# A change to a kernel

A Trainium2 kernel in raw Bass. Each change is traced through the code before it is run; then its result is given, and at the end why.

## The inputs

From the reference program:

~~~python
D_MODEL = 1024
BATCH = 1
SEQ = 1024
DEPTH = 1
DEC_BATCH = 8
DEC_SEQ = 1
PAST_LEN = 1024
PAGE_SIZE = 128
GROUPS = ((128, 1), (512, 4), (2048, 16))
N_GROUPS = 3
HD_A = 64
H_G = D_MODEL // 256
A_QKV = N_GROUPS * 3 * H_G * HD_A
A_OUT = H_G * HD_A
Q_BLOCK = 128
ATTN_SCALE = HD_A ** -0.5
N_BUCKETS = 32
REL_MAX_DIST = 2048
HB = D_MODEL // 128
DK = 128
DV = 128
B_QK = HB * DK
B_V = HB * DV
CONV_W = 4
CONV_DIM = 2 * B_QK + B_V
CHUNK = 64
N_IN = A_QKV + CONV_DIM + B_V + 2 * HB + 2 * D_MODEL
SPLIT_IDX = [A_QKV, A_QKV + CONV_DIM, A_QKV + CONV_DIM + B_V, A_QKV + CONV_DIM + B_V + HB,
             A_QKV + CONV_DIM + B_V + 2 * HB, A_QKV + CONV_DIM + B_V + 2 * HB + D_MODEL]
D_FF = -(-8 * D_MODEL // (3 * 256)) * 256
EPS = 1e-6
kernel_name = "hybrid_dilated_attn_gated_deltanet_decode_step"
_drawn_inputs = setup_inputs
def setup_inputs(seed: int = 0) -> dict:
    key = jax.random.key(seed)
    ks = jax.random.split(key, 22)
    f32 = jnp.float32
    nrm = lambda k, shape: jax.random.normal(k, shape, f32)
    lens = [min(w, PAST_LEN) for (w, _) in GROUPS]
    dt = jnp.exp(jax.random.uniform(ks[12], (DEPTH, HB), f32, math.log(1e-3), math.log(1e-1)))
    return {
        'x_prompt': nrm(ks[0], (BATCH, SEQ, D_MODEL)),
        'x_sample': nrm(ks[1], (DEC_BATCH, DEC_SEQ, D_MODEL)),
        'cache_kv_w128': nrm(ks[2], (DEPTH, DEC_BATCH, lens[0], 2, H_G, HD_A)),
        'cache_kv_w512': nrm(ks[3], (DEPTH, DEC_BATCH, lens[1], 2, H_G, HD_A)),
        'cache_kv_w2048': nrm(ks[4], (DEPTH, DEC_BATCH, lens[2], 2, H_G, HD_A)),
        'state_delta': 0.1 * nrm(ks[5], (DEPTH, DEC_BATCH, HB, DK, DV)),
        'state_conv': nrm(ks[6], (DEPTH, DEC_BATCH, CONV_W - 1, CONV_DIM)),
        'rel_bias': 0.5 * nrm(ks[7], (N_BUCKETS, N_GROUPS * H_G)),
        'norm_pre_mix': 1.0 + 0.02 * nrm(ks[8], (DEPTH, D_MODEL)),
        'w_in': nrm(ks[9], (DEPTH, D_MODEL, N_IN)) * D_MODEL ** -0.5,
        'conv_w': nrm(ks[10], (DEPTH, CONV_W, CONV_DIM)) * CONV_W ** -0.5,
        'a_log': jnp.log(jax.random.uniform(ks[11], (DEPTH, HB), f32, 1.0, 16.0)),
        'dt_bias': dt + jnp.log(-jnp.expm1(-dt)),
        'norm_delta': 1.0 + 0.02 * nrm(ks[13], (DEPTH, DV)),
        'w_branch_a': nrm(ks[14], (DEPTH, A_OUT, D_MODEL)) * A_OUT ** -0.5,
        'w_branch_b': nrm(ks[15], (DEPTH, B_V, D_MODEL)) * B_V ** -0.5,
        'w_out': nrm(ks[16], (DEPTH, D_MODEL, D_MODEL)) * D_MODEL ** -0.5,
        'norm_post_mix': 1.0 + 0.02 * nrm(ks[17], (DEPTH, D_MODEL)),
        'norm_pre_ffn': 1.0 + 0.02 * nrm(ks[18], (DEPTH, D_MODEL)),
        'w_ffn_in': nrm(ks[19], (DEPTH, D_MODEL, 2 * D_FF)) * D_MODEL ** -0.5,
        'w_ffn_out': nrm(ks[20], (DEPTH, D_FF, D_MODEL)) * D_FF ** -0.5,
        'norm_post_ffn': 1.0 + 0.02 * nrm(ks[21], (DEPTH, D_MODEL)),
    }
def setup_inputs(seed=0):
    import zlib
    import numpy as np
    out = dict(_drawn_inputs(seed))
    spreads = {}
    factors = {'norm_delta': 3.446, 'norm_post_mix': 3.485, 'norm_pre_ffn': 3.508, 'norm_post_ffn': 4.752}
    for name, (base, spread) in spreads.items():
        noise = np.random.default_rng([zlib.crc32(name.encode()), seed]).standard_normal(out[name].shape)
        drawn = base * np.exp(spread * noise) if base else spread * noise
        out[name] = __import__('jax').numpy.asarray(drawn.astype(out[name].dtype))
    for name, factor in factors.items():
        out[name] = (out[name] * factor).astype(out[name].dtype)
    return out
~~~

## The kernel

This version passes the check below. Parts that the changes do not touch are left out, as marked.

~~~python
import math
from contextlib import ExitStack
import concourse.bass as bass
from concourse import mybir
FP = mybir.dt.float32
FR = mybir.dt.float32r
ACT = mybir.ActivationFunctionType
ALU = mybir.AluOpType
AX = mybir.AxisListType
P = 128
D = 1024
L = 1024
NS = 8
NT = L // P
T = L + NS
KT = D // P
NG, HA, HD = 3, 4, 64
HB, DK = 8, 128
LEVELS = 3
# ... lines 20 to 23 left out
G3 = T // 3
A_QKV = NG * 3 * HA * HD
CONV0 = A_QKV
Z0 = CONV0 + 3 * D
BA0 = Z0 + D
GATE0 = BA0 + 2 * HB
EPS = 1e-6
CS = 28
class Event:
    def __init__(self, sem, per=1, skip=0):
        self.sem, self.per, self.skip = sem, per, skip
# ... lines 35 to 37 left out
    def __init__(self, steps, done=(), lag=1):
        self.steps, self.done, self.lag = steps, done, lag
        self.need = next(steps, None)
    def upto(self, n):
        while self.need is not None and self.need <= n:
            self.need = next(self.steps, None)
    def slot(self, p):
        self.upto(self.done[p - self.lag] if p >= self.lag else 0)
# ... lines 46 to 49 left out
def build(nc, a, o):
    ctx = ExitStack()
    with ctx:
# ... lines 53 to 78 left out
        gate_scr = dram("gate_scr", (2, HB, P, T))
# ... lines 80 to 87 left out
        ident = sb(early, "ident", [P, P])
        norm_dv = sb(early, "norm_dv", [P, 1])
        conv_new = sb(early, "conv_new", [P, 24, 3 + NS])
        ident_ones = sb(early, "ones", [P, P])
        oaT = sb(early, "oaT", [P, 2, T])
        banks = [pb(ctx, f"bank{i}") for i in range(8)]
# ... lines 94 to 188 left out
        xs = a["x_sample"].rearrange("b s d -> (b s) d")
# ... lines 190 to 207 left out
        w_in = a["w_in"][0].rearrange("(k p) n -> p k n", p=P)
# ... lines 209 to 400 left out
                def inc(ins, name):
                    ins.then_inc(E[name].sem, 1)
                def wt(eng, name, g, k):
                    if E[name].at(g, k) > 0:
                        eng.wait_ge(E[name].sem, E[name].at(g, k))
# ... lines 406 to 737 left out
        def sample_attention_block():
            with ExitStack() as s, nc.Block() as block:
                merge_load, merge_exps, merge_turn, merge, merge_take = merge_steps(s)
                W5 = 2 * HA * HD
                R = NS * HA
# ... lines 743 to 895 left out
        def sample_delta_block():
            with ExitStack() as s, nc.Block() as block:
                U = HB * NS
# ... lines 899 to 927 left out
                    c.step(nc.vector.tensor_tensor(sq[:, 1], k_, k_, ALU.mult), "sq")
# ... lines 929 to 949 left out
                    c.step(nc.vector.tensor_tensor(vn[:], t1[:], beta, ALU.mult), "vn")
# ... lines 951 to 1163 left out
        def row_block(name, src_scr, nk, chunks, weight, norm_w, resid, out, next_norm=None):
# ... lines 1165 to 1167 left out
            with ExitStack() as s, nc.Block() as block:
# ... lines 1169 to 1295 left out
                def _(act):
# ... lines 1297 to 1306 left out
                    def finish(act, q, i, j, n):
# ... lines 1308 to 1319 left out
                        if q == chunks - 1:
# ... lines 1321 to 1333 left out
                            if next_norm is not None:
                                nc.scalar.activation(junk[:n], y[j][:n], ACT.Square,
                                                     accum_out=next_stat[:n, j, 0:1]).then_inc(next_stats[j], 1)
                                act.wait_ge(next_stats[j], 3 * i + 1)
                                nc.scalar.activation(next_stat[:n, j, 1:2], next_stat[:n, j, 0:1], ACT.Ln,
                                                     scale=1.0 / D, bias=stat[:n, j, 3:4]).then_inc(next_stats[j], 1)
                                act.wait_ge(next_stats[j], 3 * i + 2)
                                nc.scalar.activation(next_stat[:n, j, 2:3], next_stat[:n, j, 1:2], ACT.Exp,
                                                     scale=-0.5).then_inc(next_stats[j], 1)
                    def turn_in(act, i, j, n):
# ... lines 1344 to 1346 left out
                        for half in range(2):
                            src = banks[4 + 2 * j + half][:].rearrange("p (k c) -> p k c", k=4)[:, :, :n]
                            nc.scalar.activation(xT_hi[:, 4 * half:4 * half + 4, bass.ds((2 * i + j) * P, n)], src,
                                                 ACT.Copy).then_inc(next_hi[j], 1)
                    def split_weights(act, q):
                        for n in range(pieces):
# ... lines 1353 to 1357 left out
                            nc.scalar.activation(w_hi[:, n * kp:(n + 1) * kp], w_raw[m % slots][:], ACT.Copy).then_inc(w_hid, 1)
# ... lines 1359 to 1363 left out
                def _(v):
# ... lines 1365 to 1373 left out
                    def finish(v, q, i, j, n):
# ... lines 1375 to 1392 left out
                        nc.vector.tensor_tensor(y[j][:n], y[j][:n], xr[j][:n], ALU.add).then_inc(normed[j], 1)
# ... lines 1394 to 1402 left out
                    def turn_in(v, i, j, n):
                        if next_norm is None:
                            return
                        for half in range(2):
                            v.wait_ge(next_hi[j], 2 * i + half + 1)
                            src = banks[4 + 2 * j + half][:].rearrange("p (k c) -> p k c", k=4)[:, :, :n]
# ... lines 1409 to 1423 left out
        def constant_steps(s):
# ... lines 1425 to 1438 left out
            def take(v):
# ... lines 1440 to 1443 left out
                for b in range(2):
                    src = banks[3 + b][:, :12 * CS].rearrange("p (k c) -> p k c", c=CS)
# ... lines 1446 to 1457 left out
        pre = [sb(hs, f"pre{m}", [P, 3 + T]) for m in range(3)]
        def heads_block():
            s = hs
            w_raw = [sb(s, f"w_raw{j}", [P, KT, P]) for j in range(2)]
            w_hi = [sb(s, f"w_hi{j}", [P, KT, P], FR) for j in range(2)]
            w_lo = [sb(s, f"w_lo{j}", [P, KT, P], FR) for j in range(2)]
            qkv = [sb(s, f"qkv{m}", [P, T]) for m in range(3)]
            qc, kc, vc = qkv
            zs, tanh, z_half = sb(s, "zs", [P, T]), sb(s, "tanh", [P, T]), sb(s, "z_half", [P, T])
            F8 = [P, NT, P]
# ... lines 1468 to 1470 left out
            ot = k_tok
            ea = sb(s, "ea", F8); eq = sb(s, "eq", F8)
            sqb = sb(s, "sqb", [P, 4, P])
            w_t = sb(s, "w_t", F8); q_dec = sb(s, "q_dec", F8)
            col = sb(s, "col", [P, 10, NT])
            t_sb = [sb(s, f"t_sb{b}", [P, 4, P]) for b in range(2)]
            u_sb = [sb(s, f"u_sb{b}", [P, 4, P]) for b in range(2)]
            x_sb = [w_t[:, 4 * b:4 * b + 4] for b in range(2)]
            u_val = sb(s, "u_val", F8)
            qe = u_val[:].rearrange("p a b -> p (a b)")
            vnew = [sb(s, f"vnew{j}", [P, P]) for j in range(2)]
            state = [sb(s, f"state{j}", [P, P]) for j in range(2)]
            gate = [sb(s, f"gate{m}", [P, T]) for m in range(2)]
# ... lines 1484 to 1486 left out
            wld = [sem("w_loaded") for j in range(2)]
            whi = [ev("w_hi", 3, 1) for j in range(2)]
            wlo = [ev("w_lo", 3, 1) for j in range(2)]
            tile_done = [ev("tile_done", 3, 1) for j in range(2)]
            group = [ev("group", 6, 2) for g in range(2)]
            evac = [ev("evac", 6, 2) for g in range(3)]
# ... lines 1493 to 1517 stand in the diff
                    fill.finish()
                fill = Filler(project(eng, HB, HB - 1), done, lag)
                recur(eng, HB - 1, fill)
# ... lines 1521 to 1528 stand in the diff
            def inc(ins, name):
                ins.then_inc(E[name].sem, 1)
# ... lines 1531 to 1537 stand in the diff
                        for k in range(KT):
                            yield m * STEPS + g * KT + k + 1
                            if k == 0 and g == 0:
                                wait(pe, wlo[j], h, u + 1)
                            if k == 0:
                                wait(pe, evac[g], h, m)
                            last = passes(banks[g][:, :G3], w_hi[j][:, k], w_lo[j][:, k],
# ... lines 1545 to 1561 stand in the diff
                    if g < 2:
                        wait(act, group[g], h, m + 1)
# ... lines 1564 to 1642 stand in the diff
                            wait(v, conv, h, 7 * cm + 1 + 2 * k)
                            nc.vector.scalar_tensor_tensor(
# ... lines 1645 to 1662 stand in the diff
                u = base[:].rearrange("p (r q) -> p r q", r=SUB)
                for j in range(1, SUB - 1):
                    n = SUB - 1 - j
                    t = prod[:, :j * n].rearrange("p (m q) -> p m q", m=j)
                    if j > 1:
                        wt(eng, "bs", i, 2 * j - 2)
                    inc(ops.tensor_tensor(t, u[:, :j, j:j + 1].to_broadcast([NB * NT, j, n]),
                                          u[:, j:j + 1, j + 1:].to_broadcast([NB * NT, j, n]), ALU.mult), "bs")
                    wt(eng, "bs", i, 2 * j - 1)
                    inc(ops.tensor_tensor(u[:, :j, j + 1:], u[:, :j, j + 1:], t, ALU.add), "bs")
                inc(ops.memset(base[:, 0:SUB * SUB:SUB + 1], 1.0), "bs")
            def base_to(sp, i):
                wait(sp, E["an"], i, 2)
                for b in range(NB):
                    r = slice(SUB * b, SUB * b + SUB)
                    sp.dma_start(base_scr[0, b].rearrange("c r q -> r c q"), ea[r, :, r]).then_inc(base_put, 16)
                sp.wait_ge(base_put, NB * 16 * i + NB * 16)
                sp.dma_start(base[:], base_scr[0].rearrange("b c r q -> (b c) (r q)")).then_inc(base_out, 16)
            def base_from(sp, i):
                wait(sp, E["bs"], i, 2 * (SUB - 2) + 1)
                sp.dma_start(base_scr[1].rearrange("b c r q -> (b c) (r q)"), base[:]).then_inc(base_got, 16)
                sp.wait_ge(base_got, 16 * i + 16)
                for b in range(NB):
                    r = slice(SUB * b, SUB * b + SUB)
                    sp.dma_start(ub[r, :, r], base_scr[1, b].rearrange("c r q -> r c q")).then_inc(base_in, 16)
            def recur_pe(pe, i, fill):
                wt(pe, "ob", i, 0)
                for n, (src, b, need) in enumerate(((1, 0, 2), (1, 1, None), (0, 0, 1), (0, 1, None),
                                                    (2, 0, 3), (2, 1, None))):
                    if need:
                        pe.wait_ge(silu.sem, silu.at(i, need))
                    if n == 5:
                        wt(pe, "k_ev", i, 1)
                    for p in range(4):
                        c = (4 * b + p) * P
                        last = nc.tensor.transpose(banks[(3, 4, 5, 6, 7, 3)[n]][:, p * P:(p + 1) * P],
# ... lines 1699 to 1718 stand in the diff
                    for p in range(4):
                        c = slice((4 * (n % 2) + p) * P, (4 * (n % 2) + p + 1) * P)
# ... lines 1721 to 1752 stand in the diff
                        for p in range(4):
                            cs = slice(p * P, (p + 1) * P)
                            u = u_sb[b][:, p] if lev else ub[:, 4 * b + p]
                            if lev < LEVELS - 1:
# ... lines 1757 to 1790 stand in the diff
                    inc(last, "ot_tr")
                fill.slot(TAIL + 1)
            def recur_act(act, i, fill):
                fill.slot(0)
                for b in range(2):
                    wt(act, "turned", i, b + 1)
                    inc(nc.scalar.activation(k_tok[:, 4 * b:4 * b + 4].rearrange("p a b -> p (a b)"),
# ... lines 1798 to 1827 stand in the diff
                    inc(nc.scalar.activation(t_sb[b][:].rearrange("p a b -> p (a b)"),
# ... lines 1829 to 1835 stand in the diff
                                             banks[6 + b][:], ACT.Copy), "u_ev")
# ... lines 1837 to 1846 stand in the diff
                wt(act, "sm", i, NT + 1)
                act.dma_start(o["delta_p"][0, 0, bass.ds(i, 1)].rearrange("o p t -> (o p) t"),
                              state[0][:]).then_inc(st_dma, 16)
                fill.slot(TAIL + 1)
                wt(act, "ob", i, 2)
                act.dma_start(ob_scr[bass.ds(i, 1)].rearrange("o p t -> (o p) t")[:, :L],
                              ob_out).then_inc(out_dma, 16)
            def recur_dve(v, i, fill):
                fill.slot(0)
                for b in range(2):
                    wt(v, "k_ev", i, b + 1)
                    kt4 = k_tok[:, 4 * b:4 * b + 4]
                    wt(v, "ssq", i, b)
# ... lines 1860 to 1875 stand in the diff
                        col[:, dst], col[:, lr], -0.5,
# ... lines 1877 to 1893 stand in the diff
                        q = 4 * (n % 2) + p
                        x = nc.vector.scalar_tensor_tensor(
# ... lines 1896 to 1950 stand in the diff
                    inc(nc.vector.tensor_tensor(vnew[c % 2][:], u_val[:, c], banks[5][:, :P], ALU.subtract), "vn")
                    wt(v, "m3", i, c + 1)
                    eg = eglast[:, bass.ds(i, 1), c:c + 1].rearrange("p a b -> p (a b)")
# ... lines 1954 to 1966 stand in the diff
                    cs = slice(512 * b, 512 * b + 512)
                    inc(nc.vector.scalar_tensor_tensor(ob_out[:, cs], banks[3 + b][:], norm_dv[:], zs[:, cs],
                                                       ALU.mult, ALU.mult), "ob")
            with nc.Block() as block:
                @block.sync
                def _(sp):
# ... lines 1973 to 1989 stand in the diff
                @block.tensor
                def _(pe):
                    constants_turn(pe)
                    constants_over(pe)
                    pipelined(pe, project_pe, recur_pe, lag=0)
                @block.scalar
# ... lines 1996 to 2002 stand in the diff
                @block.vector
                def _(v):
                    nc.vector.memset(ub[:], 0.0).then_inc(cleared, 1)
                    constants_take(v)
                    start(v, 1, E["ob"].sem, E["ssq"].sem)
# ... lines 2008 to 2021 left out
        def rows_of(prompt, sample):
            def get(t):
                return sample if isinstance(t, int) and t == NT else prompt[bass.ds(t * P, P)]
# ... lines 2025 to 2050 left out
        step, last = (2, HD - 1) if g == 2 else (1, P)
# ... lines 2052 to 2087 left out
~~~

## The check

Each version is built for the chip and then run in the instruction-level simulator with its race detector on. The run must end, and the outputs must be finite and agree with the reference within bounds. A version can fail by a data race, a semaphore race, a deadlock, NaN or inf, wrong values, a read of memory that it has not written, or a refusal by the build. The simulator fills memory that was never written with NaN and refuses most reads of bytes that still belong to an earlier tile. The race detector takes semaphore waits and drains, with what follows from them, as order. Queue order serves between TensorE's matmuls and transposes, except in the row-tile case below; on another engine it does not order a compute instruction's write after an earlier compute instruction's read, whatever the distance. It also counts as data races, when nothing orders them, two engines on one PSUM bank and 32-partition quadrant, reads included; two matmuls from different row tiles of one tiling mode into one bank and quadrant; and two Pool instructions in which different Q7 cores both read or both write the same 16 partitions, the cores being counted from each operand's start partition. A wait on an engine's compute instruction covers its earlier compute instructions. Most reads of SBUF or PSUM bytes last written under another tensor's name are refused, padding included.

## Change 1, to the kernel above

~~~diff
--- before.py
+++ after.py
@@ -1493,25 +1493,28 @@
             thalf = ev("thalf", 4); silu = ev("silu", 4); conv = ev("conv_taps", 3 * 7)
             gs = ev("gate_sig", 2, 2)
             gout = sem("gate_out")
-            D1 = dict(k_ev=2, q_ev=2, v_ev=2, turned=6, sq=2, dcol=1, drow=1, ssq=4, lncol=1, ecol=1,
-                      cols=1, diag=2, rb=4, ea_m=2, eq_m=2, ea_x=2, eq_x=2, qe_x=2, qew=1, gram=4, an=2, pt=2,
+            D1 = dict(k_ev=2, q_ev=2, v_ev=2, turned=6, sq=2, ssq=2, lncol=1, ecol=1,
+                      cols=1, rb=4, ea_m=2, eq_m=2, ea_x=2, eq_x=2, qe_x=2, qew=1, gram=4, an=2, pt=2,
                       xm=2 * LEVELS, xs=2 * LEVELS, ym=2 * LEVELS, tc=2 * LEVELS - 2, uc=2 * LEVELS,
                       diag_t=2, t0=2, bs=2 * (SUB - 2) + 1, kbe_m=1,
                       kdec_m=1, uw=4, u_ev=2, w_ev=2,
-                      sm=NT + 1, m1=NT, vn=NT, m2=NT, m3=NT, o_ev=NT, osq=1, oss=1, oln=2, on=1, ot_tr=2, ob=2,
+                      sm=NT + 1, m1=NT, vn=NT, m2=NT, m3=NT, o_ev=NT, osq=NT, oln=2, on=2, ot_tr=2, ob=2,
                       samp_m=1, cn=3)
             E = {k: ev(k, n, -1 if k in ("ob", "ssq") else 0) for k, n in D1.items()}
             out_dma = sem("ob_out"); st_dma = sem("state_out"); cleared = sem("ub_cleared")
             base_put, base_out, base_got, base_in = (sem(x) for x in ("base_put", "base_out", "base_got", "base_in"))
             base_scr = dram("base_scr", (2, NB, NT, SUB, SUB))
-            tiles = (GATE0, GATE0 + D, CONV0, CONV0 + D, CONV0 + 2 * D, Z0)
-            NTILE, QT, ZT = 6, 2, 5
+            columns = dict(a=GATE0, b=GATE0 + D, q=CONV0, k=CONV0 + D, v=CONV0 + 2 * D, z=Z0)
+            GATES, CONVS = "ab", "qkv"
             STEPS = 3 * KT
-            per_slot = [20, 4, 8, 8, 28] + LEVELS * [6] + [4] + NT * [4] + [14, 8]
+            per_slot = [10, 2, 3, 3, 44, 4] + LEVELS * [6] + [4, 2] + NT * [4] + [18, 4]
             done = sums(per_slot)
-            BASE, INVERSE, SCAN, TAIL = 4, 5, 6 + LEVELS, 6 + LEVELS + NT
-            def pipelined(eng, project, recur, lag=1):
+            BASE, DIAG, INVERSE = 4, 5, 6
+            APPLY, SCAN = INVERSE + LEVELS, INVERSE + LEVELS + 2
+            TAIL = SCAN + NT
+            def pipelined(eng, project, recur, lag=1, between=lambda: None):
                 Filler(project(eng, 0, None)).finish()
+                between()
                 with eng.Fori(0, HB - 1) as i:
                     fill = Filler(project(eng, i + 1, i), done, lag)
                     recur(eng, i, fill)
@@ -1521,8 +1524,11 @@
                 fill.finish()
             def turn_tiles(h):
                 if isinstance(h, int):
-                    return (QT, NTILE) if h == 0 else (0, QT)
-                return 0, NTILE
+                    return {2: "q", 3: "k", 4: "v", 5: "z"} if h == 0 else {0: "a", 1: "b"}
+                return {0: "a", 1: "q", 2: "k", 3: "v", 4: "b", 5: "z"}
+            def bounds(h):
+                kind = turn_tiles(h)
+                return kind, min(kind), max(kind) + 1, not (isinstance(h, int) and h == HB)
             def wait(eng, event, turn, step):
                 if not (isinstance(turn, int) and event.at(turn, step) <= 0):
                     eng.wait_ge(event.sem, event.at(turn, step))
@@ -1531,7 +1537,7 @@
             def wt(eng, name, i, k):
                 wait(eng, E[name], i, k)
             def project_pe(pe, h, prev):
-                for m in range(*turn_tiles(h)):
+                for m in turn_tiles(h):
                     j, u = m % 2, m // 2
                     for g in range(3):
                         c = slice(g * G3, (g + 1) * G3)
@@ -1545,17 +1551,19 @@
                                           xT_hi[:, k, c], xT_lo[:, k, c], k == 0, k == KT - 1)
                         last.then_inc(group[g].sem if g < 2 else tile_done[j].sem, 1)
             def project_act(act, h, prev):
-                def hi(m):
+                kind, first, end, more = bounds(h)
+                def hi(h, m):
                     j, u = m % 2, m // 2
                     wait(act, tile_done[j], h, u)
                     act.wait_ge(wld[j], (h * 3 + u) * 16)
                     split_weights_hi(act, w_hi[j][:], w_raw[j][:]).then_inc(whi[j].sem, 1)
                 def read_out(m, g):
                     j, u, c = m % 2, m // 2, slice(g * G3, (g + 1) * G3)
+                    x = kind[m]
                     if g == 0:
-                        if m < QT:
+                        if x in GATES:
                             act.wait_ge(gout, 16 + prev * 32)
-                        elif m < ZT:
+                        elif x in CONVS:
                             wait(act, conv, h, 0); wt(act, "cn", h, 0)
                         else:
                             wait(act, silu, h, 0)
@@ -1564,79 +1572,84 @@
                     else:
                         wait(act, tile_done[j], h, u + 1)
                     src = banks[g][:, :G3]
-                    if m < QT:
-                        x = nc.scalar.activation(gate[m][:, c], src, ACT.Tanh, scale=0.5)
-                    elif m < ZT:
-                        x = nc.scalar.activation(pre[m - QT][:, 3 + g * G3:3 + (g + 1) * G3], src, ACT.Copy)
+                    if x in GATES:
+                        x = nc.scalar.activation(gate[GATES.index(x)][:, c], src, ACT.Tanh, scale=0.5)
+                    elif x in CONVS:
+                        x = nc.scalar.activation(pre[CONVS.index(x)][:, 3 + g * G3:3 + (g + 1) * G3], src, ACT.Copy)
                     else:
                         x = nc.scalar.activation(z_half[:, c], src, ACT.Copy, scale=0.5)
                     x.then_inc(evac[g].sem, 1)
-                def gate_out(m):
-                    wait(act, gs, h, m + 1)
-                    act.dma_start(gate_scr[m, bass.ds(prev, 1)].rearrange("o p t -> (o p) t"),
-                                  gate[m][:]).then_inc(gout, 16)
-                def tanh_of(m):
-                    wait(act, conv, h, 7 * (m - QT) + 7)
-                    wait(act, silu, h, m - QT)
-                    nc.scalar.activation(tanh[:], qkv[m - QT][:], ACT.Tanh).then_inc(thalf.sem, 1)
-                first, end = turn_tiles(h)
-                yield 0
-                hi(first)
+                def gate_out(n):
+                    wait(act, gs, h, n + 1)
+                    act.dma_start(gate_scr[n, bass.ds(prev, 1)].rearrange("o p t -> (o p) t"),
+                                  gate[n][:]).then_inc(gout, 16)
+                def tanh_of(n):
+                    wait(act, conv, h, 7 * n + 7)
+                    wait(act, silu, h, n)
+                    nc.scalar.activation(tanh[:], qkv[n][:], ACT.Tanh).then_inc(thalf.sem, 1)
+                if first:
+                    yield 0
+                    hi(h, first)
                 yield 1
-                hi(first + 1)
+                hi(h, first + 1)
                 for m in range(first, end + 1):
-                    n = m * STEPS
+                    n, x, before = m * STEPS, kind.get(m, "end"), kind.get(m - 1, "none")
                     if m < end:
                         yield n + KT
                         read_out(m, 0)
-                    if first < m <= QT:
+                    if before in GATES:
                         yield n + KT + 1
-                        gate_out(m - 1)
+                        gate_out(GATES.index(before))
                     if m < end:
                         yield n + 2 * KT
                         read_out(m, 1)
-                    if QT < m <= ZT:
+                    if before in CONVS:
                         yield n + 2 * KT + 2
-                        tanh_of(m - 1)
+                        tanh_of(CONVS.index(before))
                     if m < end:
                         yield n + 3 * KT
                         read_out(m, 2)
                     if m + 2 < end:
                         yield n + 3 * KT
-                        hi(m + 2)
-                    if QT <= m < min(ZT, end):
+                        hi(h, m + 2)
+                    elif m + 2 == end and more:
+                        yield n + 3 * KT
+                        hi(h + 1, 0)
+                    if x in CONVS:
+                        c = CONVS.index(x)
                         wait(act, evac[2], h, m + 1)
-                        inc(nc.scalar.activation(conv_new[:, bass.ds((m - QT) * HB + h, 1)],
-                                                 pre[m - QT][:, L:L + 3 + NS].unsqueeze(1), ACT.Copy), "cn")
+                        inc(nc.scalar.activation(conv_new[:, bass.ds(c * HB + h, 1)],
+                                                 pre[c][:, L:L + 3 + NS].unsqueeze(1), ACT.Copy), "cn")
             def project_dve(v, h, prev):
-                def lo(m):
+                kind, first, end, more = bounds(h)
+                def lo(h, m):
                     j, u = m % 2, m // 2
                     wait(v, whi[j], h, u + 1)
                     split_lo(v, w_lo[j][:], w_raw[j][:], w_hi[j][:]).then_inc(wlo[j].sem, 1)
-                def silu_of(m):
-                    y = qkv[m - QT]
-                    wait(v, thalf, h, m - QT + 1)
+                def silu_of(c):
+                    y = qkv[c]
+                    wait(v, thalf, h, c + 1)
                     nc.vector.scalar_tensor_tensor(y[:], tanh[:], 1.0, y[:], ALU.add,
                                                    ALU.mult).then_inc(silu.sem, 1)
-                first, end = turn_tiles(h)
-                yield 0
-                lo(first)
+                if first:
+                    yield 0
+                    lo(h, first)
                 yield 1
-                lo(first + 1)
+                lo(h, first + 1)
                 for m in range(first, end + 1):
-                    n = m * STEPS
-                    if QT < m <= ZT:
-                        cm = m - 1 - QT
+                    n, x, before = m * STEPS, kind.get(m, "end"), kind.get(m - 1, "none")
+                    if before in CONVS:
+                        cm = CONVS.index(before)
                         yield n
                         wait(v, evac[2], h, m)
                         if prev is not None:
                             wt(v, "gram", prev, 4); wt(v, "qew", prev, 1); wt(v, "samp_m", prev, 1)
-                        x, y = pre[cm], qkv[cm]
+                        x_, y = pre[cm], qkv[cm]
                         ysm = y[:, L:].unsqueeze(2)
                         k8 = bass.ds(cm * HB + h, 1)
                         st = conv_state[:, k8].rearrange("p o (b j) -> p (o b) j", j=3)
                         cw = conv_wt[:, k8].rearrange("p o j -> p (o j)")
-                        nc.vector.tensor_scalar(y[:], x[:, 3:], cw[:, 3:4], None,
+                        nc.vector.tensor_scalar(y[:], x_[:, 3:], cw[:, 3:4], None,
                                                 ALU.mult).then_inc(conv.sem, 1)
                         for k, tap in enumerate((2, 1, 0)):
                             yield n + 4 * (k + 1)
@@ -1645,18 +1658,21 @@
                                 y[:, L:].unsqueeze(2), st[:, :, tap:tap + 1], cw[:, tap:tap + 1], ysm,
                                 ALU.mult, ALU.add).then_inc(conv.sem, 1)
                             nc.vector.scalar_tensor_tensor(
-                                y[:, :L], x[:, tap:tap + L], cw[:, tap:tap + 1], y[:, :L],
+                                y[:, :L], x_[:, tap:tap + L], cw[:, tap:tap + 1], y[:, :L],
                                 ALU.mult, ALU.add).then_inc(conv.sem, 1)
-                    if QT < m <= ZT:
                         yield n + 2 * KT + 4
-                        silu_of(m - 1)
+                        silu_of(cm)
                     if m + 2 < end:
                         yield n + 3 * KT
-                        lo(m + 2)
-                    if m < min(QT, end):
+                        lo(h, m + 2)
+                    elif m + 2 == end and more:
+                        yield n + 3 * KT
+                        lo(h + 1, 0)
+                    if x in GATES:
+                        c = GATES.index(x)
                         yield n + 3 * KT + 1
                         wait(v, evac[2], h, m + 1)
-                        nc.vector.tensor_scalar(gate[m][:], gate[m][:], 0.5, 0.5, ALU.mult,
+                        nc.vector.tensor_scalar(gate[c][:], gate[c][:], 0.5, 0.5, ALU.mult,
                                                 ALU.add).then_inc(gs.sem, 1)
             def invert_base(eng, ops, i):
                 eng.wait_ge(base_out, 16 * i + 16)
@@ -1699,20 +1715,20 @@
                                                    qkv[src][:, c:c + P], ident[:])
                     inc(last, "turned")
                 fill.slot(0)
-                wt(pe, "k_ev", i, 2); wt(pe, "q_ev", i, 2); wt(pe, "v_ev", i, 1)
+                wt(pe, "k_ev", i, 2); wt(pe, "q_ev", i, 2); wt(pe, "v_ev", i, 1); wt(pe, "cols", i, 1)
                 for n in range(4):
-                    if n == 2:
-                        fill.slot(1)
-                    wt(pe, "diag", i, n // 2 + 1)
-                    src = (kbe if n < 2 else kdec)[:, 4 * (n % 2):4 * (n % 2) + 4]
-                    inc(nc.tensor.matmul(banks[4 + n][:], ident_ones[:], src.rearrange("p a b -> p (a b)"),
-                                         start=True, stop=True), "rb")
+                    for p in range(4):
+                        c = col[:, 4 if n < 2 else 2, 4 * (n % 2) + p:4 * (n % 2) + p + 1]
+                        last = nc.tensor.transpose(banks[4 + n][:, p * P:(p + 1) * P], c.to_broadcast([P, P]),
+                                                   ident[:])
+                    inc(last, "rb")
                 wt(pe, "v_ev", i, 2)
                 for n in range(4):
+                    if n:
+                        fill.slot(n)
                     if n == 1:
                         wt(pe, "ea_m", i, 1)
                     if n == 2:
-                        fill.slot(2)
                         wt(pe, "ea_m", i, 2)
                     if n == 3:
                         wt(pe, "eq_m", i, 1); wt(pe, "qe_x", i, 1)
@@ -1721,32 +1737,32 @@
                         last = nc.tensor.matmul(banks[3 + n][:, p * P:(p + 1) * P], kc[:, c],
                                                 (kc if n < 2 else qc)[:, c], start=True, stop=True)
                     inc(last, "gram")
-                fill.slot(3)
+                t_bank, u_bank, x_bank = (7, 4), (3, 5), (6, 5)
+                fill.slot(BASE)
                 wt(pe, "an", i, 2); wt(pe, "pt", i, 2); wt(pe, "eq_m", i, 2); wt(pe, "qe_x", i, 2)
-                t_bank, u_bank = (7, 4), (3, 5)
-                fill.slot(BASE)
                 pe.wait_ge(base_in, NB * 16 * i + NB * 16)
                 for b in range(2):
                     for p in range(4):
                         last = nc.tensor.transpose(banks[t_bank[b]][:, p * P:(p + 1) * P], ub[:, 4 * b + p], ident[:])
                     inc(last, "diag_t")
+                fill.slot(DIAG)
                 for lev in range(LEVELS):
                     for b in range(2):
                         n = 2 * lev + b
-                        fill.upto(done[INVERSE + lev] - 4 + b + 1)
+                        fill.upto(done[INVERSE + lev] - 5 + 2 * b)
                         if lev:
                             wt(pe, "tc", i, n - 1)
+                            if b:
+                                wt(pe, "uc", i, n - 1)
                         else:
                             wt(pe, "t0", i, b + 1)
-                        if n:
-                            wt(pe, "xs", i, n)
                         for p in range(4):
-                            last = nc.tensor.matmul(banks[6][:, p * P:(p + 1) * P], ea[:, 4 * b + p],
+                            last = nc.tensor.matmul(banks[x_bank[b]][:, p * P:(p + 1) * P], ea[:, 4 * b + p],
                                                     t_sb[b][:, p], start=True, stop=True)
                         inc(last, "xm")
                     for b in range(2):
                         n = 2 * lev + b
-                        fill.upto(done[INVERSE + lev] - 2 + b + 1)
+                        fill.upto(done[INVERSE + lev] - 1 + b)
                         wt(pe, "xs", i, n + 1)
                         if lev:
                             wt(pe, "uc", i, n - 1)
@@ -1757,34 +1773,38 @@
                                 nc.tensor.matmul(banks[t_bank[b]][:, cs], u, x_sb[b][:, p], start=True, stop=True)
                             last = nc.tensor.matmul(banks[u_bank[b]][:, cs], x_sb[b][:, p], u, start=True, stop=True)
                         inc(last, "ym")
-                fill.slot(SCAN - 1)
-                wt(pe, "tc", i, 2 * LEVELS - 2); wt(pe, "uc", i, 2 * LEVELS); wt(pe, "kbe_m", i, 1)
+                fill.slot(APPLY)
+                wt(pe, "tc", i, 2 * LEVELS - 2); wt(pe, "kbe_m", i, 1)
                 for b in range(2):
+                    wt(pe, "uc", i, 2 * LEVELS - 1 + b)
                     for p in range(4):
                         last = nc.tensor.matmul(banks[6 + b][:, p * P:(p + 1) * P], u_sb[b][:, p],
                                                 vb[:, 4 * b + p], start=True, stop=True)
                     inc(last, "uw")
                     for p in range(4):
-                        last = nc.tensor.matmul(banks[4 - b][:, p * P:(p + 1) * P], kbe[:, 4 * b + p],
+                        last = nc.tensor.matmul(banks[3 + b][:, p * P:(p + 1) * P], kbe[:, 4 * b + p],
                                                 u_sb[b][:, p], start=True, stop=True)
                     inc(last, "uw")
-                wt(pe, "u_ev", i, 2); wt(pe, "w_ev", i, 2); wt(pe, "qew", i, 1); wt(pe, "kdec_m", i, 1)
+                fill.slot(APPLY + 1)
+                wt(pe, "qew", i, 1); wt(pe, "kdec_m", i, 1)
                 for c in range(NT):
                     ws, ob, db = banks[5], banks[6 + c % 2], banks[3 + c % 2]
+                    if c < 2:
+                        wt(pe, "u_ev", i, c + 1); wt(pe, "w_ev", i, c + 1)
                     wt(pe, "sm", i, c + 1)
                     inc(nc.tensor.matmul(ws[:, :P], w_t[:, c], state[c % 2][:], start=True, stop=True), "m1")
                     if c >= 2:
-                        wt(pe, "o_ev", i, c - 1)
+                        wt(pe, "osq", i, c - 1)
                     nc.tensor.matmul(ob[:, :P], q_dec[:, c], state[c % 2][:], start=True, stop=False)
-                    fill.upto(done[SCAN + c] - 2)
+                    fill.upto(done[SCAN + c] - 3)
                     wt(pe, "vn", i, c + 1)
                     inc(nc.tensor.matmul(db[:, :P], kdec[:, c], vnew[c % 2][:], start=True, stop=True), "m3")
                     inc(nc.tensor.matmul(ob[:, :P], eq[:, c], vnew[c % 2][:], start=False, stop=True), "m2")
                     fill.slot(SCAN + c)
                 fill.slot(TAIL)
                 wt(pe, "sm", i, NT + 1)
-                wt(pe, "on", i, 1)
                 for b in range(2):
+                    wt(pe, "on", i, b + 1)
                     for p in range(4):
                         last = nc.tensor.transpose(banks[3 + b][:, p * P:(p + 1) * P], ot[:, 4 * b + p],
                                                    ident[:])
@@ -1798,30 +1818,26 @@
                                              banks[3 + b][:], ACT.Copy), "k_ev")
                 for b in range(2):
                     wt(act, "turned", i, b + 3)
-                    if b == 0:
-                        wt(act, "ssq", i, 2)
-                    else:
-                        wt(act, "ssq", i, 3)
-                    inc(nc.scalar.activation(sqb[:].rearrange("p a b -> p (a b)"), banks[5 + b][:],
-                                             ACT.Square), "q_ev")
-                wt(act, "ssq", i, 4)
+                    for p in range(4):
+                        x = banks[5 + b][:, p * P:(p + 1) * P]
+                        last = nc.scalar.activation(x, x, ACT.Square, accum_out=col[:, 1, 4 * b + p:4 * b + p + 1])
+                    inc(last, "q_ev")
+                wt(act, "ssq", i, 2); wt(act, "q_ev", i, 2)
                 inc(nc.scalar.activation(col[:, 0:2], col[:, 0:2], ACT.Ln, bias=eps_col[:]), "lncol")
-                fill.slot(1)
+                nc.scalar.preload_act_table(ACT.Tanh)
                 wt(act, "cols", i, 1)
                 inc(nc.scalar.activation(col[:, 6:8], col[:, 4:6], ACT.Exp), "ecol")
-                wait(act, silu, i, 3); wait(act, evac[2], i, NTILE)
-                nc.scalar.activation(tanh[:], z_half[:], ACT.Tanh).then_inc(thalf.sem, 1)
-                fill.slot(2)
+                fill.slot(1)
                 for b in range(2):
                     wt(act, "ea_m", i, b + 1)
                     inc(nc.scalar.activation(ea[:, 4 * b:4 * b + 4], ea[:, 4 * b:4 * b + 4], ACT.Exp), "ea_x")
+                fill.slot(3)
                 for b in range(2):
                     wt(act, "eq_m", i, b + 1)
                     inc(nc.scalar.activation(qe[:, 512 * b:512 * b + 512], banks[6 + b][:], ACT.Exp), "qe_x")
-                for b in range(2):
-                    wt(act, "eq_m", i, b + 1)
                     inc(nc.scalar.activation(eq[:, 4 * b:4 * b + 4], eq[:, 4 * b:4 * b + 4], ACT.Exp), "eq_x")
-                fill.slot(3)
+                wait(act, silu, i, 3); wait(act, evac[2], i, 6)
+                nc.scalar.activation(tanh[:], z_half[:], ACT.Tanh).then_inc(thalf.sem, 1)
                 fill.upto(done[BASE])
                 for b in range(2):
                     wt(act, "diag_t", i, b + 1)
@@ -1829,7 +1845,7 @@
                                              banks[(7, 4)[b]][:], ACT.Copy), "t0")
                 for lev in range(LEVELS):
                     fill.slot(INVERSE + lev)
-                fill.slot(SCAN - 1)
+                fill.slot(APPLY)
                 for b in range(2):
                     wt(act, "uw", i, 2 * b + 1)
                     inc(nc.scalar.activation(u_val[:, 4 * b:4 * b + 4].rearrange("p a b -> p (a b)"),
@@ -1837,10 +1853,12 @@
                 for c in range(NT):
                     fill.slot(SCAN + c)
                     wt(act, "m2", i, c + 1)
-                    inc(nc.scalar.activation(ot[:, c], banks[6 + c % 2][:, :P], ACT.Copy), "o_ev")
+                    x = banks[6 + c % 2][:, :P]
+                    inc(nc.scalar.activation(ot[:, c], x, ACT.Copy), "o_ev")
+                    inc(nc.scalar.activation(x, x, ACT.Square, accum_out=col[:, 8, c:c + 1]), "osq")
                 fill.slot(TAIL)
                 nc.scalar.preload_act_table_set("natural_log_exp_and_others")
-                wt(act, "oss", i, 1)
+                wt(act, "osq", i, NT)
                 inc(nc.scalar.activation(col[:, 8], col[:, 8], ACT.Ln, scale=1.0 / DK, bias=eps_col[:]), "oln")
                 wt(act, "oln", i, 1)
                 inc(nc.scalar.activation(col[:, 8], col[:, 8], ACT.Exp, scale=-0.5), "oln")
@@ -1860,16 +1878,12 @@
                     inc(nc.vector.tensor_tensor(sqb[:], kt4, kt4, ALU.mult), "sq")
                     wt(v, "sq", i, b + 1)
                     inc(nc.vector.reduce_sum(col[:, 0, 4 * b:4 * b + 4], sqb[:], AX.X), "ssq")
-                for b in range(2):
-                    wt(v, "q_ev", i, b + 1)
-                    inc(nc.vector.reduce_sum(col[:, 1, 4 * b:4 * b + 4], sqb[:], AX.X), "ssq")
                 beta_h = beta_all[:, bass.ds(i, 1)].rearrange("p o t -> p (o t)")
                 for b in range(2):
                     wt(v, "turned", i, b + 5)
                     bank = banks[(7, 3)[b]][:].rearrange("p (a b) -> p a b", a=4)
                     bt = beta_h[:, 4 * b:4 * b + 4].unsqueeze(2).to_broadcast([P, 4, P])
                     inc(nc.vector.tensor_tensor(vb[:, 4 * b:4 * b + 4], bank, bt, ALU.mult), "v_ev")
-                fill.slot(1)
                 wt(v, "lncol", i, 1)
                 for dst, lr, st in ((3, 0, 1), (2, 1, 2), (5, 0, 3), (4, 0, 0)):
                     x = nc.vector.scalar_tensor_tensor(
@@ -1877,17 +1891,7 @@
                         stage_g[:, st, bass.ds(i, 1)].rearrange("p o t -> p (o t)"), ALU.mult, ALU.add)
                 inc(x, "cols")
                 wt(v, "cols", i, 1)
-                for dst, c in ((kbe, 4), (kdec, 2)):
-                    inc(nc.vector.tensor_tensor(dst[:], ident[:].unsqueeze(1).to_broadcast(F8),
-                                                col[:, c].unsqueeze(2).to_broadcast(F8), ALU.mult), "diag")
-                wait(v, thalf, i, 4)
-                wt(v, "ob", i, 0)
-                nc.vector.scalar_tensor_tensor(zs[:], tanh[:], 1.0, z_half[:], ALU.add,
-                                               ALU.mult).then_inc(silu.sem, 1)
-                fill.slot(2)
-                for n in range(4):
-                    if n == 2:
-                        v.wait_ge(out_dma, 16 + i * 16)
+                def bounded(n):
                     wt(v, "rb", i, n + 1)
                     dst = ea if n < 2 else eq
                     for p in range(4):
@@ -1896,55 +1900,65 @@
                             dst[:, q], banks[4 + n][:, p * P:(p + 1) * P], col[:, 3, q:q + 1],
                             mask[:, n // 2], ALU.add, ALU.min)
                     inc(x, "ea_m" if n < 2 else "eq_m")
-                wt(v, "qe_x", i, 2)
-                inc(nc.vector.tensor_tensor(q_dec[:], qc[:, :L].rearrange("p (a b) -> p a b", a=8),
-                                            qe.rearrange("p (a b) -> p a b", a=8), ALU.mult), "qew")
+                bounded(0)
+                bounded(1)
+                v.wait_ge(out_dma, 16 + i * 16)
+                bounded(2)
                 for b in range(2):
                     bs = slice(4 * b, 4 * b + 4)
                     wt(v, "gram", i, b + 1); wt(v, "ea_x", i, b + 1)
                     inc(nc.vector.scalar_tensor_tensor(
                         ea[:, bs].rearrange("p a b -> p (a b)"), banks[3 + b][:], -1.0,
                         ea[:, bs].rearrange("p a b -> p (a b)"), ALU.mult, ALU.mult), "an")
+                bounded(3)
+                fill.slot(1)
+                wt(v, "qe_x", i, 2)
+                inc(nc.vector.tensor_tensor(q_dec[:], qc[:, :L].rearrange("p (a b) -> p a b", a=8),
+                                            qe.rearrange("p (a b) -> p a b", a=8), ALU.mult), "qew")
                 for b in range(2):
                     bs = slice(4 * b, 4 * b + 4)
                     wt(v, "gram", i, b + 3); wt(v, "eq_x", i, b + 1)
                     inc(nc.vector.tensor_tensor(
                         eq[:, bs].rearrange("p a b -> p (a b)"), banks[5 + b][:],
                         eq[:, bs].rearrange("p a b -> p (a b)"), ALU.mult), "pt")
+                wait(v, thalf, i, 4)
+                wt(v, "ob", i, 0)
+                nc.vector.scalar_tensor_tensor(zs[:], tanh[:], 1.0, z_half[:], ALU.add,
+                                               ALU.mult).then_inc(silu.sem, 1)
                 wait(v, silu, i, 4)
                 for n, x in enumerate((qc, kc, vc, zs)):
                     x = nc.vector.tensor_copy(samp[:, n, bass.ds(i, 1)], x[:, L:].unsqueeze(1))
                 inc(x, "samp_m")
-                fill.slot(3)
+                fill.upto(STEPS)
+                invert_base(v, nc.vector, i)
                 wt(v, "ecol", i, 1)
                 for dst, c, name in ((kbe, 6, "kbe_m"), (kdec, 7, "kdec_m")):
                     inc(nc.vector.tensor_tensor(dst[:], k_tok[:], col[:, c].unsqueeze(2).to_broadcast(F8),
                                                 ALU.mult), name)
-                fill.upto(done[BASE] - 16)
-                invert_base(v, nc.vector, i)
+                v.wait_ge(st_dma, 16 + i * 16)
+                inc(nc.vector.memset(state[0][:], 0.0), "sm")
                 fill.upto(done[BASE])
                 for lev in range(LEVELS):
-                    fill.slot(INVERSE + lev)
                     for b in range(2):
                         wt(v, "xm", i, 2 * lev + b + 1)
                         inc(nc.vector.tensor_tensor(
-                            x_sb[b], banks[6][:].rearrange("p (a b) -> p a b", a=4),
+                            x_sb[b], banks[(6, 5)[b]][:].rearrange("p (a b) -> p a b", a=4),
                             level_mask[:, lev].unsqueeze(1).to_broadcast([P, 4, P]), ALU.mult), "xs")
+                    fill.slot(INVERSE + lev)
+                    four = lambda bank: banks[bank][:].rearrange("p (a b) -> p a b", a=4)
                     for b in range(2):
                         wt(v, "ym", i, 2 * lev + b + 1)
-                        four = lambda bank: banks[bank][:].rearrange("p (a b) -> p a b", a=4)
                         if lev < LEVELS - 1:
                             inc(nc.vector.tensor_tensor(t_sb[b][:], t_sb[b][:], four((7, 4)[b]), ALU.add), "tc")
                         u = u_sb[b][:] if lev else ub[:, 4 * b:4 * b + 4]
                         inc(nc.vector.tensor_tensor(u_sb[b][:], u, four((3, 5)[b]), ALU.add), "uc")
-                fill.slot(SCAN - 1)
+                fill.slot(APPLY)
                 for b in range(2):
                     wt(v, "uw", i, 2 * b + 2)
                     inc(nc.vector.tensor_copy(
                         w_t[:, 4 * b:4 * b + 4],
-                        banks[4 - b][:].rearrange("p (a b) -> p a b", a=4)), "w_ev")
-                v.wait_ge(st_dma, 16 + i * 16)
-                inc(nc.vector.memset(state[0][:], 0.0), "sm")
+                        banks[3 + b][:].rearrange("p (a b) -> p a b", a=4)), "w_ev")
+                fill.slot(APPLY + 1)
                 wt(v, "u_ev", i, 2)
                 for c in range(NT):
                     wt(v, "m1", i, c + 1)
@@ -1954,13 +1968,11 @@
                     inc(nc.vector.scalar_tensor_tensor(state[(c + 1) % 2][:], state[c % 2][:], eg,
                                                        banks[3 + c % 2][:, :P], ALU.mult, ALU.add), "sm")
                     fill.slot(SCAN + c)
-                wt(v, "o_ev", i, NT)
-                inc(nc.vector.tensor_tensor(u_val[:], ot[:], ot[:], ALU.mult), "osq")
-                wt(v, "osq", i, 1)
-                inc(nc.vector.reduce_sum(col[:, 8], u_val[:], AX.X), "oss")
                 wt(v, "oln", i, 2)
-                inc(nc.vector.tensor_tensor(ot[:], ot[:], col[:, 8].unsqueeze(2).to_broadcast(F8),
-                                            ALU.mult), "on")
+                for b in range(2):
+                    bs = slice(4 * b, 4 * b + 4)
+                    inc(nc.vector.tensor_tensor(ot[:, bs], ot[:, bs],
+                                                col[:, 8, bs].unsqueeze(2).to_broadcast([P, 4, P]), ALU.mult), "on")
                 fill.slot(TAIL)
                 for b in range(2):
                     wt(v, "ot_tr", i, b + 1)
@@ -1973,17 +1985,18 @@
                     constants_load(sp)
                     sp.wait_ge(cleared, 1)
                     def load(h, prev, recur=False):
-                        for m in range(*turn_tiles(h)):
-                            if m == ZT and recur:
+                        for m, kind in turn_tiles(h).items():
+                            if m == 3 and recur:
                                 base_to(sp, prev)
+                            if m == 5 and recur:
+                                base_from(sp, prev)
                             j, u = m % 2, m // 2
                             wait(sp, wlo[j], h, u)
-                            sp.dma_start(w_raw[j][:], w_in[:, :, bass.ds(tiles[m] + (prev if m < QT else h) * P, P)]
-                                         ).then_inc(wld[j], 16)
+                            sp.dma_start(w_raw[j][:], w_in[:, :, bass.ds(
+                                columns[kind] + (prev if kind in GATES else h) * P, P)]).then_inc(wld[j], 16)
                     load(0, None)
                     with sp.Fori(0, HB - 1) as i:
                         load(i + 1, i, True)
-                        base_from(sp, i)
                     load(HB, HB - 1)
                     base_to(sp, HB - 1)
                     base_from(sp, HB - 1)
@@ -1996,7 +2009,8 @@
                 def _(act):
                     start(act, 16, gout, st_dma, out_dma)
                     constants_over(act)
-                    pipelined(act, project_act, recur_act)
+                    pipelined(act, project_act, recur_act, 1,
+                              lambda: nc.scalar.preload_act_table_set("natural_log_exp_and_others"))
                     act.wait_ge(gout, 16 + HB * 32)
                     act.wait_ge(st_dma, 16 + HB * 16)
                     act.wait_ge(out_dma, 16 + HB * 16)
~~~

### Trace

1. Hunks in order.
- `D1` drops `dcol`, `drow`, `diag`, `oss`. `ssq` becomes 2, `osq` NT, `on` 2. `tiles` becomes `columns`, and `per_slot` and the slot names change.
- `turn_tiles` gives kinds: a,q,k,v,b,z in the loop, q,k,v,z at turn 0, a,b at turn HB.
- `project_act` and `project_dve` index by kind and prepare weight tile 0 of the next turn.
- PE: `rb` comes from transposes of broadcast `col` into banks 4 to 7. `x_bank` is (6,5), and the apply step uses banks 3+b.
- ACT: q is squared in place in banks 5 and 6 with `accum_out` in `col[:, 1]`. The scan output is squared in place in banks 6 and 7 with `accum_out` in `col[:, 8]`.
- DVE: `bounded(n)`, an earlier `invert_base` and state memset, `on` in two halves.
- SP: `base_to` before tile 3, `base_from` before tile 5. A table preload goes between turn 0 and the loop.

2. Slot sums. 10+2+3+3+44+4 = 66, then 3·6 gives 84, 4+2 gives 90, 8·4 gives 122, and 18+4 gives 144 = 6·24. There are 21 entries, so `done[TAIL+1]` = `done[20]` exists.

3. Does preparing the next turn's tile 0 count rightly? At turn 0, m=4, `hi(1, 0)` waits for `wld[0]` ≥ 3·16 = 48. Loads on j=0 are m=2 and m=4 of turn 0 and m=0 of turn 1, which is three. `tile_done[0].at(1,0)` = 3−1 = 2, tiles 2 and 4. In the middle, h=4: `hi(5,0)` waits for 240, and 2+3·4+1 = 15 loads give 240. Last, h=7: `hi(8,0)` is fed by `load(HB, HB - 1)`. At h=8 `more` is False. The counts hold.

4. Kinds as strings: `"end"` and `"none"` are not substrings of "ab" or "qkv". In `read_out`, `x` is rebound only inside the chosen branch, and the convolution uses `x_`, so `if x in GATES` still sees the kind.

5. Can SP, DVE, ACT and PE wait in a ring at the base? Before `an`, PE needs at most step 18, inside tile 0, whose `w_lo` came from the previous turn. DVE `fill.upto(24)` runs `lo(h,2)`, which needs `hi(h,2)`. ACT reaches it in `fill.upto(done[BASE])` after its `eq_x`. Tile 2 is loaded before `base_to`, and its `wlo[0]` wait concerns tile 0. ACT may then stop at `gate_out(0)` for `gs`, which DVE gives at step 25 after `invert_base`; that needs only `base_out` from SP. `base_from` needs `bs`, with no dependence on tile 5. The conv at step 48 waits for `samp_m` of prev, issued earlier on DVE. No ring appears.

6. `rb`: transposing a column broadcast gives out[i,j] = col[j], the same row broadcast as ones times the diagonal. The new `wt(pe, "cols", i, 1)` covers `col` 4 and 2. Bank 7 is freed by `v_ev` 1, banks 5 and 6 by `q_ev` 2, bank 4 by `k_ev` 2. The gram banks 3, 4, 5, 6 follow `v_ev` 2, `ea_m` 1, `ea_m` 2, and `eq_m` 1 with `qe_x` 1. DVE puts `bounded(3)` after `an`, which needs grams 1 and 2 only, so gram 4 is not waited for in a circle.

7. The q squares: `nc.scalar.activation(x, x, ACT.Square, accum_out=...)`. Each 128-column piece of banks 5 and 6 is read and written by one instruction, after `turned` 3 or 4. No other instruction read that piece earlier in this stage. The output is fp32, which ScalarE may write to PSUM. `col[:, 1]` of the last turn was read by DVE before `ob`, which PE waited for before `turned`. `wt(act, "q_ev", i, 2)` stands before the Ln. Ordered.

8. Inversion: at lev 0 bank 5 is free by `pt` 2. `xm` b=1 at lev 1 is n=3 and waits for `uc` n−1 = 2, the u read of bank 5 for b=1 in lev 0. `ym` b=1 then overwrites bank 5 after `xs` 4. In the apply step bank 3 has `uc` 5, bank 4 has `tc` 4. At c=0 bank 5 has `uc` 6, and banks 6 and 3 have `u_ev` 1 and `w_ev` 1; c=1 takes the second pair. Closed.

9. The scan output on ACT is the other in-place square:
`x = banks[6 + c % 2][:, :P]`
`inc(nc.scalar.activation(ot[:, c], x, ACT.Copy), "o_ev")`
`inc(nc.scalar.activation(x, x, ACT.Square, accum_out=col[:, 8, c:c + 1]), "osq")`
At i=0, c=0: ACT passes `m2` ≥ 1. The Copy reads bank 6, columns 0 to 127, and raises `o_ev` to 1 on completion. The Square then writes the same 128 columns. Does anything order that write after the Copy's read? There is no `wt(act, "o_ev", i, c + 1)`, no drain and no filler call between the two lines. The preceding `m2` wait concerns PE only. The check's rule for non-TensorE engines is explicit: queue order does not order a write after an earlier read. The same pair stands at c=3 in bank 7 and at c=7 in bank 7.

10. Could another route give the order? Any wait on `o_ev` would have to stand on ACT between the two instructions, and the printed lines leave no room. The old code only read the bank here, with squares made by DVE from `ot` after `wt(v, "o_ev", i, NT)`. Moving the square onto PSUM removed that wait. Elsewhere the discipline is visible: DVE waits for `ssq` b before writing `sqb` again. The pair is unordered.

11. Remaining tail: PE reuse of the bank waits for `osq` c−1, so PE is ordered. Ln waits for `osq` NT, and Exp for `oln` 1. `on` in halves matches PE's `on` b+1. `state[0]`'s memset waits for `st_dma`. The set name given to `preload_act_table_set`, `natural_log_exp_and_others`, stands in the passing version too, and the ScalarE page lists it.

12. Weighing: no count error, ring or missing producer was found. The Square's write over the bytes that the Copy reads is unordered on every schedule, from the first scan chunk of the first head. The forecast is a data race in PSUM bank 6, between two ScalarE instructions.

Verdict before the run: it fails with a data race (chance of passing: 5 in 100).

### Result

The version passed the check. It also gave the right result on a Trainium2 chip.

## Why change 1 passed

A near version failed with a data race:

~~~text
PsumBankConflict: PSUM bank conflict (core 0): Activation READ(bank6) and the earlier DVE READ(bank6) both use PSUM bank 6, partitions 0-31, and nothing orders them: the earlier instruction is DVE instruction #371 and engine Activation is only synchronized with DVE instructions through #367.
[cut]
~~~

From that version to this one:

~~~diff
--- before.py
+++ after.py
@@ -1832,10 +1832,8 @@
                     wt(act, "ea_m", i, b + 1)
                     inc(nc.scalar.activation(ea[:, 4 * b:4 * b + 4], ea[:, 4 * b:4 * b + 4], ACT.Exp), "ea_x")
-                for b in range(2):
-                    wt(act, "rb", i, b + 3)
-                    inc(nc.scalar.activation(qe[:, 512 * b:512 * b + 512], banks[6 + b][:], ACT.Exp), "qe_x")
                 fill.slot(3)
                 for b in range(2):
                     wt(act, "eq_m", i, b + 1)
+                    inc(nc.scalar.activation(qe[:, 512 * b:512 * b + 512], banks[6 + b][:], ACT.Exp), "qe_x")
                     inc(nc.scalar.activation(eq[:, 4 * b:4 * b + 4], eq[:, 4 * b:4 * b + 4], ACT.Exp), "eq_x")
                 wait(act, silu, i, 3); wait(act, evac[2], i, 6)
~~~

The riskiest place is bank 6 after the `rb` transposes. DVE's `bounded(2)` reads it through `banks[4 + n]`, and ScalarE's `qe_x` Exp reads it through `banks[6 + b][:]`. The check's stated rules count two engines on one bank and quadrant as a race, reads included, and the PSUM page says such reads collide on trn2.

In this version `wt(act, "eq_m", i, b + 1)` stands before the Exp. `eq_m` 1 is raised by the last read in `bounded(2)`, on bank 6. `eq_m` 2 is raised by the last read in `bounded(3)`, on bank 7. So DVE has left each bank before ScalarE enters it.

The near version waited only with `wt(act, "rb", i, b + 3)`. That orders the Exp after PE's write and leaves it beside DVE's read. Its message names Activation READ(bank6) and DVE READ(bank6), with DVE known only through #367 and the read being #371. Likely #367 is the last instruction of `bounded(1)`, covered by `ea_m` 2, and #371 the fourth read of `bounded(2)`.

PE's fourth gram overwrites bank 6 only after `wt(pe, "eq_m", i, 1); wt(pe, "qe_x", i, 1)`, so both readers are done by then. That DVE's later `pt` read follows the Exp comes from the same chain, through `gram` 4.

The trace in hindsight. Step 12 went wrong in its forecast. It held, from steps 9 and 10, that the Square's write to `x` races with the Copy's read in `inc(nc.scalar.activation(ot[:, c], x, ACT.Copy), "o_ev")`, "on every schedule". The facts were read correctly: no wait on `o_ev` is printed between the two. The run reported nothing for this pair, although the check's stated rule says queue order does not order a write after an earlier read. Result and rule disagree here, and neither the printed code nor the result shows why. The simulator pass by itself says nothing about the chip; the separate chip run gave the right result.

No step compared ScalarE's Exp with DVE's read of the same bank. Step 6 followed only PE's reuse, with "`eq_m` 1 with `qe_x` 1". Setting `banks[6 + b][:]` beside `banks[4 + n]` at n = 2 and 3, with the `eq_m` wait between, would have shown before the run both the danger and its closing. The slot sums in step 2 recount correctly.

To carry over. When a change moves a ScalarE read of a PSUM bank that VectorE also reads, check that the two reads are ordered with each other, directly or through a chain, and not only each behind the TensorE producer's write.
